# A change to a kernel

A Trainium2 kernel in raw Bass. Each change is traced through the code before it is run; then its result is given, and at the end why.

## The inputs

From the reference program:

~~~python
D_MODEL = 1024
BATCH = 1
SEQ = 512
DEPTH = 1
HEAD_DIM = 64
FOX_HEADS = 8
SWA_Q_HEADS = 8
SWA_KV_HEADS = 2
SWA_GROUP = SWA_Q_HEADS // SWA_KV_HEADS
WINDOW = 128
Q_BLOCK = 128
ROPE_THETA = 10000.0
D_FF = -(-8 * D_MODEL // (3 * 256)) * 256
DEEPNORM_ALPHA = (2 * DEPTH) ** 0.25
DEEPNORM_BETA = (8 * DEPTH) ** -0.25
LN_EPS = 1e-5
FOX_W = FOX_HEADS * HEAD_DIM
SWA_QW = SWA_Q_HEADS * HEAD_DIM
SWA_KVW = SWA_KV_HEADS * HEAD_DIM
IN_COLS = 3 * FOX_W + FOX_HEADS + SWA_QW + 2 * SWA_KVW + 2 * D_MODEL
kernel_name = "fox_swa_sink_gated_hybrid_deepnorm"
_drawn_inputs = setup_inputs
def setup_inputs(seed: int = 0) -> dict:
    key = jax.random.key(seed)
    ks = jax.random.split(key, 16)
    L = DEPTH
    nrm = jax.random.normal
    x = nrm(ks[0], (BATCH, SEQ, D_MODEL), jnp.float32)
    col_scale = jnp.concatenate([
        jnp.ones((2 * FOX_W,), jnp.float32),
        jnp.full((FOX_W,), DEEPNORM_BETA, jnp.float32),
        jnp.ones((FOX_HEADS + SWA_QW + SWA_KVW,), jnp.float32),
        jnp.full((SWA_KVW,), DEEPNORM_BETA, jnp.float32),
        jnp.ones((2 * D_MODEL,), jnp.float32)])
    w_in = nrm(ks[1], (L, D_MODEL, IN_COLS), jnp.float32) * (D_MODEL ** -0.5) * col_scale
    b_forget = 1.0 + 0.1 * nrm(ks[2], (L, FOX_HEADS), jnp.float32)
    attn_sinks = 0.5 * nrm(ks[3], (L, SWA_Q_HEADS), jnp.float32)
    w_o_fox = nrm(ks[4], (L, FOX_W, D_MODEL), jnp.float32) * (FOX_W ** -0.5)
    w_o_swa = nrm(ks[5], (L, SWA_QW, D_MODEL), jnp.float32) * (SWA_QW ** -0.5)
    w_out = nrm(ks[6], (L, D_MODEL, D_MODEL), jnp.float32) * (D_MODEL ** -0.5) * DEEPNORM_BETA
    ln1_g = 1.0 + 0.02 * nrm(ks[7], (L, D_MODEL), jnp.float32)
    ln1_b = 0.02 * nrm(ks[8], (L, D_MODEL), jnp.float32)
    w_gate = nrm(ks[9], (L, D_MODEL, D_FF), jnp.float32) * (D_MODEL ** -0.5)
    w_up = nrm(ks[10], (L, D_MODEL, D_FF), jnp.float32) * (D_MODEL ** -0.5)
    w_down = nrm(ks[11], (L, D_FF, D_MODEL), jnp.float32) * (D_FF ** -0.5) * DEEPNORM_BETA
    ln2_g = 1.0 + 0.02 * nrm(ks[12], (L, D_MODEL), jnp.float32)
    ln2_b = 0.02 * nrm(ks[13], (L, D_MODEL), jnp.float32)
    return {"x": x, "w_in": w_in, "b_forget": b_forget, "attn_sinks": attn_sinks,
            "w_o_fox": w_o_fox, "w_o_swa": w_o_swa, "w_out": w_out,
            "ln1_g": ln1_g, "ln1_b": ln1_b, "w_gate": w_gate, "w_up": w_up,
            "w_down": w_down, "ln2_g": ln2_g, "ln2_b": ln2_b}
def setup_inputs(seed=0):
    import zlib
    import numpy as np
    out = dict(_drawn_inputs(seed))
    spreads = {}
    factors = {'b_forget': 64.0,
     'attn_sinks': 31.676,
     'ln1_g': 2.756,
     'ln1_b': 2.87,
     'ln2_g': 8.362,
     'ln2_b': 7.942}
    for name, (base, spread) in spreads.items():
        noise = np.random.default_rng([zlib.crc32(name.encode()), seed]).standard_normal(out[name].shape)
        drawn = base * np.exp(spread * noise) if base else spread * noise
        out[name] = __import__('jax').numpy.asarray(drawn.astype(out[name].dtype))
    for name, factor in factors.items():
        out[name] = (out[name] * factor).astype(out[name].dtype)
    return out
~~~

## The kernel

This version passes the check below. Parts that the changes do not touch are left out, as marked.

~~~python
from contextlib import ExitStack
import numpy as np
import concourse.bass as bass
from concourse import mybir
ALU = mybir.AluOpType
ACT = mybir.ActivationFunctionType
F32 = mybir.dt.float32
F32R = mybir.dt.float32r
BF16 = mybir.dt.bfloat16
AX_X = mybir.AxisListType.X
P = 128
SEQ = 512
D = 1024
D_FF = 2816
HD = 64
HEADS = 8
FOX_W = HEADS * HD
KV_W = 2 * HD
# ... lines 19 to 22 left out
TB = SEQ // P
KC = D // P
FT = D_FF // P
N_QS = (0, 1, 4, 5)
N_VK = (2, 3)
N_QF = 6
N_KF = 10
N_V = 14
N_G = 18
# ... lines 32 to 46 stand in the diff
PAIRS = FT // 2
PARTS = 6
A11, A21, A12, A22, D5, S6 = range(PARTS)
S7, S3 = A21, D5
W11, W12, W22, W21 = range(4)
T1, T3, T2, T4 = range(4)
BX, BY, BZ = 4, 6, 2
PRODUCTS = ((D5, True, T1, BZ, True), (A11, False, W11, BX, True), (S3, False, W22, BZ, False),
            (S6, True, T2, BX, False), (A12, False, W21, BY, True), (S7, True, T3, BX, False),
            (A22, True, T4, BX, False))
M5, M1, M3, M6, M2, M7, M4 = range(len(PRODUCTS))
ITEMS = len(PRODUCTS) * PAIRS
RING = 8
DN_RAW = 4
# ... lines 61 to 67 left out
VK_BANKS = slice(1, 5)
K_BANK = 7
C_BANK = 0
V_BANKS = (2, 3, 4, 7)
# ... lines 72 to 77 stand in the diff
    return [a for a in range(UNITS) if unit_step(a) + stage == n]
def proj_bank(n):
    if n in N_QS:
# ... lines 81 to 96 left out
def half(g):
    return slice(g * HD, (g + 1) * HD)
def bias_rows(g):
    return slice((1 - g) * HD, (1 - g) * HD + 32)
# ... lines 101 to 111 stand in the diff
        def at(name, kb, shape, dt=F32):
            return nc.alloc_sbuf_tensor_at(name, shape, dt, offset=base + int(kb * 1024))
        def sem(name):
            return ctx.enter_context(nc.semaphore(name))
        xh = at("xh", 0, [P, KC, SEQ], F32R)
# ... lines 117 to 128 stand in the diff
        kl_s = at("kl_s", 52, [P, SEQ], F32R)
        v_s = at("v_s", 54, [P, TB, 2, 2 * HD], F32R)
        rope1 = [at("rope1_even", 58, [P, SEQ]), at("rope1_odd", 134, [P, SEQ])]
        rope2 = at("rope2", 60, [P, SEQ])
        rope3 = at("rope3", 62, [P, SEQ])
        gates = at("gates", 32, [P, KC, 2, SEQ])
        hTh = at("hTh", 32, [P, KC, SEQ], F32R)
        hTl = at("hTl", 48, [P, KC, SEQ], F32R)
# ... lines 137 to 146 left out
        parts = at("parts", 80, [P, PAIRS, PARTS * 2 * P])
# ... lines 148 to 154 left out
        mt1 = at("mt1", 136, [P, SEQ])
        mt2 = at("mt2", 138, [P, SEQ])
        mg = at("mg", 140, [P, 2, SEQ])
# ... lines 158 to 164 stand in the diff
        bias_l32 = at("bias_l32", 191.5, [32, SEQ])
        tri = at("tri", 195.5, [P, P])
        ones = at("ones", 196, [P, P])
        stack = at("stack", 196.5, [P, TB, 64])
# ... lines 169 to 188 left out
        tw = nc.dram_tensor("tw", (PAIRS, 4, P, 512), F32, kind="Internal").ap()
        ps = ctx.enter_context(nc.psum_tensor("ps", [P, 8, 512], F32))
# ... lines 191 to 195 left out
        slab_landed = [sem(f"slab_landed{r}") for r in range(RAW)]
        cs_landed = sem("cs_landed")
        cs_tok_landed = sem("cs_tok_landed")
        late_landed = [sem(f"late_landed{k}") for k in range(len(LATE))]
# ... lines 200 to 207 left out
        hi_ready = sem("hi_ready")
        lo_ready = sem("lo_ready")
        slab_done = sem("slab_done")
# ... lines 211 to 268 left out
        ln_left = sem("ln_left")
        ln_right = sem("ln_right")
        hT_done = sem("hT_done")
# ... lines 272 to 281 stand in the diff
        item_hi = sem("item_hi")
        item_ready = sem("item_ready")
        item_done = sem("item_done")
# ... lines 285 to 287 left out
        def slot(ring, n, width=D):
            start = slot_start(n)
            return ring[:, start:start + width]
        def slot_start(n):
            return 2 * D + KC // 2 * VK_W if n == N_VK[1] else n % SPL * D
        def raw_of(n):
            if n < FIRST:
                return first_raw[:, n, 0:width_of(n)]
            return raw[:, (n % RAW) * D:(n % RAW + 1) * D]
        def ready(n):
            return n + 1 if n < N_FF else n + 1 - len(LATE)
        def landed_count(n):
            late = sum(m % RAW == n % RAW for m in LATE if m < n)
            return 16 * ((n - FIRST) // RAW + 1 - late)
        def width_of(n):
            return KC // 2 * VK_W if n in N_VK else D
        def item_part(e):
            p, i = divmod(e, PAIRS)
            return parts[:, i, PRODUCTS[p][0] * 2 * P:(PRODUCTS[p][0] + 1) * 2 * P]
        def item_raw(e):
            return raw[:, e % DN_RAW * 512:(e % DN_RAW + 1) * 512]
        def item_slot(ring, e):
            return ring[:, item_offset(e):item_offset(e) + 512]
        block = ctx.enter_context(nc.Block())
        @block.sync
        def _(sp):
            def load(n):
                if n < FIRST:
                    src = vk_slabs[n - N_VK[0]]
                    sp.dma_start(first_raw[:, n, 0:width_of(n)], src).then_inc(first_landed[n], 16)
                else:
                    sp.dma_start(raw[:, (n % RAW) * D:(n % RAW + 1) * D], slabs[n - 2])\
                        .then_inc(slab_landed[n % RAW], 16)
            for c in range(KC):
                sp.dma_start(x_raw[:, c, :], xT[c]).then_inc(x_landed[c], 16)
# ... lines 323 to 327 left out
            sp.dma_start(cs[:, :, :], rope).then_inc(cs_landed, 16)
            for n in range(2, FIRST + RAW):
                load(n)
                if n == 2:
                    sp.dma_start(cs_tok[:, :, :, :], rope_tok).then_inc(cs_tok_landed, 16)
            def load_ring(first, end):
                with sp.Fori(0, (end - first) // RAW) as i:
                    for r in range(RAW):
                        n = first + r
                        sp.wait_ge(lo_ready, i * RAW + ready(n) - RAW)
                        sp.dma_start(raw[:, (n % RAW) * D:(n % RAW + 1) * D],
                                     slabs[bass.ds(i * RAW + (n - 2), 1)].rearrange("a p n -> (a p) n"))\
                            .then_inc(slab_landed[n % RAW], 16)
            load_ring(FIRST + RAW, N_FF - len(LATE))
            for k in range(len(LATE)):
                n = N_FF - len(LATE) + k
                sp.wait_ge(lo_ready, ready(n) - RAW)
                load(n)
# ... lines 346 to 360 stand in the diff
                for q in range(2):
                    sp.wait_ge((ln_left, ln_right)[q], TB + t + 1)
                    cols = slice(512 * q, 512 * q + 512)
                    sp.dma_start(out[t * P:(t + 1) * P, cols], res[:, t, cols]).then_inc(out_landed, 16)
            sp.wait_ge(out_landed, 16 * 2 * TB)
        @block.gpsimd
        def _(pool):
# ... lines 368 to 370 left out
            pool.memset(stack[:, :, :], 1.0).then_inc(consts_made, 1)
# ... lines 372 to 384 left out
            pool.dma_start(sel_sb[:, :], sel).then_inc(small_landed, 16)
            pool.dma_start(bf_sb[:, :], b_forget.partition_broadcast(P)).then_inc(small_landed, 16)
            pool.dma_start(sink_sb[:, :], sinks.partition_broadcast(P)).then_inc(small_landed, 16)
            for k in range(len(N_QS)):
                pool.wait_ge(rope_rot, k + 1)
                if k == 0:
                    pool.wait_ge(cs_landed, 16)
# ... lines 392 to 397 stand in the diff
            pool.dma_start(ln1p[:, 1, :], ln1_b.partition_broadcast(P)).then_inc(res_landed, 16)
            def right_half(k):
                r = res[:, k % TB, D // 2:D]
                b = (ln1p, ln2p)[k // TB][:, 1, D // 2:D]
# ... lines 402 to 442 stand in the diff
                pool.tensor_tensor(part(i, S3), part(i, S6), part(i, A12), ALU.add).then_inc(s3_made, 1)
            pool.wait_ge(ln2_landed, 32)
            pool.wait_ge(ln_right, RIGHT_BY_POOL[-1])
            right_half(RIGHT_BY_POOL[-1])
        @block.scalar
        def _(act):
            def slab_hi(n):
                if n < FIRST:
                    act.wait_ge(first_landed[n], 16)
                else:
                    act.wait_ge(slab_landed[n % RAW], landed_count(n))
                    act.wait_ge(slab_done, n - SPL + 1)
                act.activation(slot(sh, n, width_of(n)), raw_of(n), ACT.Copy).then_inc(hi_ready, 1)
            def late_slab_hi(k):
                act.wait_ge(late_landed[k], 16)
                act.activation(late_sh[:, k, :], late_raw[:, k, :], ACT.Copy).then_inc(late_hi, 1)
            def rope_rotate(n, k):
                b = proj_bank(n)
                act.wait_ge(slab_done, n + 1)
# ... lines 462 to 562 left out
            def h_hi(t):
                act.wait_ge(hT_done, t + 1)
                for q in range(2):
                    src = ps[:, WOUT_BANKS[t][q], :].rearrange("p (c k) -> p c k", c=4)
# ... lines 567 to 584 left out
            for n in range(1, N_WOUT + KC - WOUT_TAIL + 1):
# ... lines 586 to 617 left out
                    if n == m + 1 + (k >= 2):
                        rope_split(m, k)
                if N_WO < n <= N_WOUT:
# ... lines 621 to 678 stand in the diff
                    if e == M7 * PAIRS + RING + 5 * (k - TB):
                        rstd_root(k)
# ... lines 681 to 684 left out
        def _(dve):
            def slab_lo(n):
                dve.wait_ge(hi_ready, ready(n))
                w = width_of(n)
                dve.tensor_tensor(slot(sl, n, w), raw_of(n), slot(sh, n, w).bitcast(F32),
                                  ALU.subtract).then_inc(lo_ready, 1)
            def late_slab_lo(k):
                dve.wait_ge(late_hi, k + 1)
                low(late_sl[:, k, :], late_raw[:, k, :], late_sh[:, k, :]).then_inc(late_lo, 1)
            def low(dst, src, hi):
                return dve.tensor_tensor(dst, src, hi.bitcast(F32), ALU.subtract)
            def rope_cosine(n, k):
                dve.wait_ge(slab_done, n + 1)
# ... lines 698 to 701 left out
                dve.scalar_tensor_tensor(out=rope1[k % 2][:, :], in0=ps[:, proj_bank(n), :],
                                         scalar=SCALE, in1=cs[:, 0, :],
                                         op0=ALU.mult, op1=ALU.mult).then_inc(rope_cos, 1)
            def rope_add(k):
                dve.wait_ge(rope_sin, k + 1)
                dve.wait_ge(rope_cos, k + 1)
                dve.tensor_tensor(rope1[k % 2][:, :], rope1[k % 2][:, :], rope3[:, :], ALU.add).then_inc(rope_sum, 1)
# ... lines 709 to 855 left out
            def take_o(a):
                j, g = unit_place(a)
                dst = o_s if a < 8 else o_f
# ... lines 859 to 917 left out
            def root_end(k):
                _, _, r, y = (rstd[:, k % 2, q:q + 1] for q in range(4))
# ... lines 920 to 947 left out
            def to_variance(t):
                first, second = residual(t, 0), residual(t, 1)
                statistics(t, 0, first)
                variance(t, statistics(t, 1, second))
            def h_lo(t):
                tok = slice(t * P, (t + 1) * P)
                for q in range(2):
                    dve.wait_ge(hT_hi, 2 * t + q + 1)
                    src = ps[:, WOUT_BANKS[t][q], :].rearrange("p (c q) -> p c q", c=4)
# ... lines 957 to 1028 left out
            scale_both(2)
            to_variance(3)
            centre_both(3)
# ... lines 1032 to 1060 stand in the diff
                if before:
                    dve.wait_ge(bank_taken, before)
                else:
# ... lines 1064 to 1071 left out
            def take_bank(p, b):
# ... lines 1073 to 1084 left out
                else:
                    into_residual(2 + b, 0, BX + b, ALU.add, 0)
            def take_product(p):
                dve.wait_ge(item_done, PAIRS * (p + 1))
                for b in range(2):
                    take_bank(p, b)
# ... lines 1091 to 1101 stand in the diff
                    take_product(e // PAIRS - 1)
                if e == M4 * PAIRS + 3:
                    dve.wait_ge(block0_done, 1)
                    take_bank(M7, 0)
                    dve.wait_ge(item_done, PAIRS * (M7 + 1))
# ... lines 1107 to 1130 left out
            dve.wait_ge(item_done, ITEMS)
# ... lines 1132 to 1136 left out
        def _(pe):
# ... lines 1138 to 1201 left out
            def values(a):
                _, g = unit_place(a)
# ... lines 1204 to 1206 left out
                for kb, (col, w) in enumerate(key_regions(a)):
                    v = v_s[:, kb, g, :] if a < 8 else v_f[:, kb, a - 8, :]
                    for part in (pth, ptl):
                        last = pe.matmul(ps[:, O_BANK, kb * P:kb * P + w], v, part[:, col:col + w],
                                         start=(kb == 0 and part is pth), stop=(kb == TB - 1 and part is ptl),
                                         skip_group_check=True)
                last.then_inc(pv_done, 1)
            def cumulative():
                pe.wait_ge(fg_dve, 14)
                pe.wait_ge(qk_taken, 8)
                pe.matmul(ps[:, C_BANK, 0:TB * HEADS], tri[:, :], fg[:, 9, :], start=True, stop=False,
                          skip_group_check=True)
# ... lines 1219 to 1250 left out
            def slab(n, between):
# ... lines 1252 to 1255 left out
                if n in N_VK:
                    for t in range(TB):
                        dst = ps[:, VK_BANKS.start + t, 0:VK_W]
# ... lines 1259 to 1286 left out
            def first_slabs():
                for c in range(KC):
                    for n in range(2):
                        dst = ps[:, proj_bank(n), :]
# ... lines 1291 to 1332 left out
            def by_blocks(n0, first, count, lhs, banks, slab_wait, hook, signal_slabs):
                end = first + count - 1
                for t in range(TB):
# ... lines 1336 to 1339 left out
                    for c, q in order:
# ... lines 1341 to 1345 left out
                        if signal_slabs and t == TB - 1:
                            if q == 1:
                                last.then_inc(slab_done, 1)
                        elif c == end:
                            last.then_inc(block_done, 1)
            for c in range(KC - WOUT_TAIL):
                n = N_WOUT + c
                pe.wait_ge(lo_ready, n + 1)
# ... lines 1354 to 1361 left out
                last.then_inc(slab_done, 1)
            def turn_h(t):
# ... lines 1364 to 1368 left out
                last.then_inc(hT_done, 1)
            def wait_wout(c):
                pe.wait_ge(lo_ready, N_WOUT + c + 1)
# ... lines 1372 to 1377 left out
            by_blocks(N_WOUT, KC - WOUT_TAIL, WOUT_TAIL, merged, WOUT_BANKS, wait_wout, between_wout, True)
            def ff_slab(n, f, w, tokens, signal):
                for c in range(KC):
                    last = mm3(ps[:, FF_BANKS[f % 2][w], tokens], *cut(n, c * P, (c + 1) * P),
                               hTh[:, c, tokens], hTl[:, c, tokens], start=(c == 0), stop=(c == KC - 1))
                if signal:
                    last.then_inc(slab_done, 1)
# ... lines 1385 to 1390 stand in the diff
                elif r == 2:
                    turn_h(3)
# ... lines 1393 to 1405 stand in the diff
                dst = ps[:, bank + b, :]
                tok = slice(b * P, (b + 1) * P)
                lh, ll = ah[:, e % RING, tok], al[:, e % RING, tok]
                rh, rl = item_slot(sh, e), item_slot(sl, e)
                start, stop = first and i == 0, i == PAIRS - 1
# ... lines 1411 to 1417 stand in the diff
                    elif p == M2:
                        pe.wait_ge(ff_done, FT)
                    elif p == M7:
# ... lines 1421 to 1426 left out
                if b == 1:
                    last.then_inc(item_done, 1)
# ... lines 1429 to 1456 left out
def lay_out_slabs(w_in, w_o_fox, w_o_swa, w_out, w_gate, w_up, w_down):
    cols = np.cumsum([FOX_W, FOX_W, FOX_W, HEADS, FOX_W, KV_W, KV_W, D, D])
    qf, kf, vf, fl, qs, ks, vs, gf, gs = np.split(w_in, cols[:-1], axis=1)
    def by_columns(w):
        n = w.shape[1] // P
        return w.reshape(KC, P, n, P).transpose(2, 1, 0, 3).reshape(n, P, D)
    qs = qs.reshape(D, 2, 4, HD).transpose(0, 2, 1, 3).reshape(D, FOX_W)
    os_ = w_o_swa.reshape(2, 4, HD, D).transpose(1, 0, 2, 3).reshape(FOX_W, D)
    qs = by_columns(qs)
    v = vf.reshape(4, 2, P, FOX_W).transpose(0, 2, 1, 3).reshape(4, P, D)
    gates = np.stack([by_columns(gf), by_columns(gs)], axis=1).reshape(16, P, D)
# ... lines 1468 to 1489 stand in the diff
        "sel": head_selector(),
        "b_forget": np.ascontiguousarray(a["b_forget"][0]),
        "sinks": np.ascontiguousarray(a["attn_sinks"][0]),
        "ln1_g": np.ascontiguousarray(a["ln1_g"][0]),
# ... lines 1494 to 1504 left out
~~~

## The check

Each version is built for the chip and then run in the instruction-level simulator with its race detector on. The run must end, and the outputs must be finite and agree with the reference within bounds. A version can fail by a data race, a semaphore race, a deadlock, NaN or inf, wrong values, a read of memory that it has not written, or a refusal by the build. The simulator fills memory that was never written with NaN and refuses most reads of bytes that still belong to an earlier tile.

## Change 1, to the kernel above

~~~diff
--- before.py
+++ after.py
@@ -32,15 +32,15 @@
 N_WO = 34
 N_WOUT = 42
 N_FF = 50
-N_DN = N_FF + 2 * FT
-SLABS = N_DN
+FF_PLAIN = 2
+N_SEVEN = FT - FF_PLAIN
 VK_W = 2 * KV_W + HEADS
 FIRST = 4
 HALF_AFTER = (0, 3)
 RAW = 2
 SPL = 4
 AHEAD = SPL - 1
-LATE = tuple(range(N_FF, N_FF + 4))
+LATE = tuple(range(N_FF, N_FF + 2 * FF_PLAIN))
 LATE_STEP = N_WOUT + 1
 PART = (slice(0, D // 2), slice(D // 2, D))
 WOUT_TAIL = 4
@@ -72,6 +72,16 @@
 O_BANK = 1
 WOUT_BANKS = ((6, 7), (0, 1), (2, 3), (4, 5))
 FF_BANKS = ((6, 7), (0, 1))
+P1, P5, P6, P2, P7, P3, P4 = range(1, 8)
+SEVEN = 7
+X_BANK = (2, 4)
+YZ_BANK = (3, 5)
+HALF = SEQ // 2
+V5, V6, V7 = range(3)
+RAW_A11, RAW_S1, RAW_S3, RAW_A12, RAW_A22, RAW_BLOCKS = range(6)
+W_SLOT = {P1: 0, P5: 1, P6: 2, P7: 3, P2: 4, P3: 5, P4: 6}
+SPLITS = ((RAW_A11, 0, 2, P5), (RAW_S1, 2, 1, P6), (RAW_S3, 3, 2, P7), (RAW_A12, 5, 2, P4))
+ITEM_SLOT = (7, 0, 1, 2, 4, 3, 5, 6)
 def unit_step(a):
     return 6 + a if a < 8 else 19 + a - 8
 def units_at(n, stage):
@@ -101,11 +111,11 @@
 def zero_rows(g):
     return slice((1 - g) * HD + 32, (1 - g) * HD + HD)
 def item_offset(e):
-    return (N_DN + e // 2) % SPL * D + e % 2 * 512
+    return ITEM_SLOT[e % RING] * 512
 def unit_place(a):
     u = a % 8
     return u // 2, u % 2
-def program(nc, xT, x, slabs, vk_slabs, wdn, rope, rope_tok, sel, b_forget, sinks, ln1_g, ln1_b, ln2_g, ln2_b, out):
+def program(nc, xT, x, slabs, vk_slabs, gu, wdn, rope, rope_tok, sel, b_forget, sinks, ln1_g, ln1_b, ln2_g, ln2_b, out):
     ctx = ExitStack()
     with ctx:
         base = -(-nc.sbuf_base // 64) * 64
@@ -117,12 +127,13 @@
         xl = at("xl", 16, [P, KC, SEQ], F32R)
         mh = at("mh", 0, [P, KC, SEQ], F32R)
         ml = at("ml", 16, [P, KC, SEQ], F32R)
-        stage = at("stage", 0, [P, 4, 512])
-        tsum = at("tsum", 8, [P, 4, 512])
+        vt = at("vt", 0, [P, 3, 2, KC // 2, HALF], F32R)
         ah = at("ah", 0, [P, RING, 2 * P], F32R)
         al = at("al", 8, [P, RING, 2 * P], F32R)
-        sg = at("sg", 16, [P, 2, SEQ])
-        ln2p = at("ln2p", 20, [P, 2, D])
+        sg = at("sg", 24, [P, 2, SEQ])
+        zt = at("zt", 28, [P, 2, HALF])
+        up2 = at("up2", 30, [P, 2, HALF])
+        ln2p = at("ln2p", 32, [P, 2, D])
         x_raw = at("x_raw", 32, [P, KC, SEQ])
         q_s = at("q_s", 32, [P, HEADS, SEQ], F32R)
         kh_s = at("kh_s", 48, [P, 2, SEQ], F32R)
@@ -158,7 +169,9 @@
         late_sh = at("late_sh", 88, [P, len(LATE), D], F32R)
         late_sl = at("late_sl", 104, [P, len(LATE), D], F32R)
         late_raw = at("late_raw", 120, [P, len(LATE), D])
+        hT_f = at("hT_f", 120, [P, KC, SEQ])
         raw = at("raw", 151, [P, RAW * D])
+        raw_f = [at("raw_f_even", 149, [P, RAW_BLOCKS, 512]), at("raw_f_odd", 191.5, [P, RAW_BLOCKS, 512])]
         sh = at("sh", 159, [P, SPL * D + 64], F32R)
         sl = at("sl", 175.25, [P, SPL * D + 64], F32R)
         cs = at("cs", 191.5, [P, 2, SEQ])
@@ -272,10 +285,26 @@
         hT_hi = sem("hT_hi")
         hT_ready = sem("hT_ready")
         silu_done = sem("silu_done")
+        hT_kept = sem("hT_kept")
+        v_sum = sem("v_sum")
+        v_hi_made = sem("v_hi_made")
+        v_lo_made = sem("v_lo_made")
+        column_landed = [sem(f"column_landed{r}") for r in range(2)]
+        s13_made = [sem(f"s13_made{r}") for r in range(2)]
+        s2_made = sem("s2_made")
+        s4_made = sem("s4_made")
+        split_hi = sem("split_hi")
+        split_lo = sem("split_lo")
+        product_done = sem("product_done")
+        x_kept = sem("x_kept")
+        z_kept = sem("z_kept")
+        up2_made = sem("up2_made")
+        gate_made = sem("gate_made")
         ff_done = sem("ff_done")
-        stage_landed = sem("stage_landed")
-        t_summed = sem("t_summed")
-        t_stored = sem("t_stored")
+        t_copied = sem("t_copied")
+        t_first = sem("t_first")
+        t_second = sem("t_second")
+        t_made = sem("t_made")
         part_made = sem("part_made")
         s3_made = sem("s3_made")
         item_landed = [sem(f"item_landed{r}") for r in range(DN_RAW)]
@@ -346,15 +375,21 @@
                 if k == 0:
                     sp.wait_ge(slab_done, N_WOUT)
                 sp.dma_start(late_raw[:, k, :], slabs[LATE[k] - 2]).then_inc(late_landed[k], 16)
-            load_ring(LATE[-1] + 1, SLABS)
+            for k in range(N_SEVEN):
+                if k == 0:
+                    sp.wait_ge(lo_ready, N_FF)
+                elif k == 1:
+                    sp.wait_ge(hT_done, TB)
+                else:
+                    sp.wait_ge(split_lo, 4 * (k - 1))
+                sp.dma_start(raw_f[k % 2][:, :, :], gu[k][:, 0:RAW_BLOCKS, :]).then_inc(column_landed[k % 2], 16)
             for e in range(ITEMS):
                 p, i = divmod(e, PAIRS)
                 _, summed, w, _, _ = PRODUCTS[p]
                 if e == 0:
-                    sp.wait_ge(t_stored, 16 * PAIRS)
-                if e < DN_RAW:
-                    sp.wait_ge(lo_ready, ready(N_DN - 2) + e // 2)
-                else:
+                    sp.wait_ge(t_made, 16 * PAIRS)
+                    sp.wait_ge(split_lo, 4 * (N_SEVEN - 1))
+                if e >= DN_RAW:
                     sp.wait_ge(item_ready, e - DN_RAW + 1)
                 sp.dma_start(item_raw(e), (tw if summed else wdn)[i, w]).then_inc(item_landed[e % DN_RAW], 16)
             for t in range(TB):
@@ -392,6 +427,23 @@
                 else:
                     pool.wait_ge(rope_sum, k)
                 pool.tensor_tensor(rope3[:, :], rope2[:, :], cs[:, 1, :], ALU.mult).then_inc(rope_sin, 1)
+            def flat(a):
+                return a.rearrange("q (a b) n -> q a (b n)", b=2)
+            def t_sums(i):
+                pool.dma_start(flat(tw[i]), flat(wdn[i])).then_inc(t_copied, 16)
+                pool.wait_ge(t_copied, 16 * (i + 1))
+                pool.dma_start(flat(tw[i, T1:T3 + 1]), flat(wdn[i, W12:W22 + 1]), accum_op=ALU.add,
+                               max_dma_last_dim=4096).then_inc(t_first, 16)
+                pool.wait_ge(t_first, 16 * (i + 1))
+                pool.dma_start(flat(tw[i, T2:T2 + 1]), flat(tw[i, T1:T1 + 1]), accum_op=ALU.add,
+                               max_dma_last_dim=4096).then_inc(t_second, 16)
+                pool.wait_ge(t_second, 16 * (i + 1))
+                pool.dma_start(flat(tw[i, T4:T4 + 1]), flat(tw[i, T2:T2 + 1]), accum_op=ALU.add,
+                               max_dma_last_dim=4096).then_inc(t_made, 16)
+            T_FIRST = 7
+            pool.wait_ge(slab_done, N_QF)
+            for i in range(T_FIRST):
+                t_sums(i)
             pool.wait_ge(pv_done, UNITS)
             pool.dma_start(res[:, :, :], x.rearrange("(t p) d -> p t d", p=P)).then_inc(res_landed, 16)
             pool.dma_start(ln1p[:, 0, :], ln1_g.partition_broadcast(P)).then_inc(res_landed, 16)
@@ -402,41 +454,19 @@
                 pool.wait_ge(ln_scaled, RIGHT_BY_POOL.index(k) + 1)
                 pool.tensor_tensor(r, r, b, ALU.add).then_inc(ln_right, 1)
             pool.wait_ge(res_landed, 48)
+            for i in range(T_FIRST, PAIRS):
+                t_sums(i)
             for k in RIGHT_BY_POOL[:-1]:
                 right_half(k)
-            pool.wait_ge(slab_done, N_FF)
+            for k in range(N_SEVEN):
+                pool.wait_ge(column_landed[k % 2], 16 * (k // 2 + 1))
+                pool.dma_start(raw_f[k % 2][:, RAW_S1:RAW_S3 + 1, :], gu[k][:, RAW_BLOCKS:, :], accum_op=ALU.add)\
+                    .then_inc(s13_made[k % 2], 16)
+            pool.wait_ge(product_done, SEVEN * N_SEVEN)
             pool.dma_start(ln2p[:, 0, :], ln2_g.partition_broadcast(P)).then_inc(ln2_landed, 16)
             pool.dma_start(ln2p[:, 1, :], ln2_b.partition_broadcast(P)).then_inc(ln2_landed, 16)
-            def load_stage(i):
-                pool.dma_start(stage[:, :, :], wdn[i].rearrange("q p n -> p q n")).then_inc(stage_landed, 16)
-            def weight_sums(i):
-                pool.wait_ge(stage_landed, 16 * (i + 1))
-                if i:
-                    pool.wait_ge(t_stored, 16 * i)
-                pool.tensor_tensor(tsum[:, T1:T3 + 1, :], stage[:, W11:W12 + 1, :], stage[:, W12:W22 + 1, :], ALU.add)\
-                    .then_inc(t_summed, 1)
-                pool.wait_ge(t_summed, 3 * i + 1)
-                pool.tensor_tensor(tsum[:, T2, :], tsum[:, T1, :], stage[:, W22, :], ALU.add).then_inc(t_summed, 1)
-                pool.wait_ge(t_summed, 3 * i + 2)
-                pool.tensor_tensor(tsum[:, T4, :], tsum[:, T2, :], stage[:, W21, :], ALU.add).then_inc(t_summed, 1)
-                pool.wait_ge(t_summed, 3 * i + 3)
-                pool.dma_start(tw[i].rearrange("q p n -> p q n"), tsum[:, :, :]).then_inc(t_stored, 16)
-                if i + 1 < PAIRS:
-                    load_stage(i + 1)
             def part(i, k):
                 return parts[:, i, k * 2 * P:(k + 1) * 2 * P]
-            def hidden_sums(i):
-                pool.wait_ge(ff_done, 2 * i + 2)
-                pool.tensor_tensor(part(i, D5), part(i, A21), part(i, A22), ALU.subtract).then_inc(part_made, 1)
-                pool.wait_ge(part_made, 3 * i + 1)
-                pool.tensor_tensor(part(i, S6), part(i, D5), part(i, A11), ALU.subtract).then_inc(part_made, 1)
-                pool.tensor_tensor(part(i, S7), part(i, A11), part(i, A21), ALU.subtract).then_inc(part_made, 1)
-            load_stage(0)
-            weight_sums(0)
-            for i in range(PAIRS):
-                if i + 1 < PAIRS:
-                    weight_sums(i + 1)
-                hidden_sums(i)
             pool.wait_ge(part_made, 3 * PAIRS)
             for i in range(PAIRS):
                 pool.wait_ge(item_ready, M5 * PAIRS + i + 1)
@@ -621,58 +651,109 @@
                     m = n - 1 - N_WO
                     act.wait_ge(merge_sum, m + 1)
                     act.activation(mh[:, m, :], mg[:, m % 2, :], ACT.Copy).then_inc(merge_hi, 1)
+            def keep_h(t, q):
+                src = ps[:, WOUT_BANKS[t][q], :].rearrange("p (c k) -> p c k", c=4)
+                act.activation(hT_f[:, 4 * q:4 * q + 4, t * P:(t + 1) * P], src, ACT.Copy).then_inc(hT_kept, 1)
+            def silu(f):
+                if f < FF_PLAIN:
+                    act.wait_ge(slab_done, N_FF + 2 * f + 1)
+                    act.activation(sg[:, f % 2, :], ps[:, FF_BANKS[f % 2][0], :], ACT.Silu).then_inc(silu_done, 1)
+                else:
+                    act.wait_ge(gate_made, f - FF_PLAIN + 1)
+                    act.activation(sg[:, f % 2, :], sg[:, f % 2, :], ACT.Silu).then_inc(silu_done, 1)
+            def v_hi_of(j, src, dst):
+                act.wait_ge(v_sum, j)
+                act.activation(dst, src, ACT.Copy).then_inc(v_hi_made, 1)
+            def column_hi(k, u):
+                first, at_slot, blocks, user = SPLITS[u]
+                if u == 0:
+                    act.wait_ge(s13_made[k % 2], 16 * (k // 2 + 1))
+                elif u == 1:
+                    act.wait_ge(s2_made, k + 1)
+                elif u == 3:
+                    act.wait_ge(s4_made, k + 1)
+                if k:
+                    act.wait_ge(product_done, SEVEN * (k - 1) + user)
+                elif u == 0:
+                    act.wait_ge(slab_done, N_FF)
+                act.activation(sh[:, 512 * at_slot:512 * (at_slot + blocks)],
+                               raw_f[k % 2][:, first:first + blocks, :].rearrange("p b n -> p (b n)"), ACT.Copy)\
+                    .then_inc(split_hi, 1)
+            def keep_x(k, q):
+                if q == 0:
+                    act.wait_ge(ff_done, k + 1)
+                act.wait_ge(product_done, SEVEN * k + (P6 if q else P1))
+                act.activation(sg[:, k % 2, q * HALF:(q + 1) * HALF], ps[:, X_BANK[k % 2], 0:HALF], ACT.Copy)\
+                    .then_inc(x_kept, 1)
+            def keep_z(k):
+                act.wait_ge(product_done, SEVEN * k + P5)
+                if k >= 2:
+                    act.wait_ge(up2_made, k - 1)
+                act.activation(zt[:, k % 2, :], ps[:, YZ_BANK[k % 2], HALF:SEQ], ACT.Copy).then_inc(z_kept, 1)
+            def item_split(e):
+                p, i = divmod(e, PAIRS)
+                if p == M5:
+                    act.wait_ge(part_made, 3 * i + 1)
+                if e == M1 * PAIRS:
+                    act.wait_ge(part_made, 3 * PAIRS)
+                if p == M3:
+                    act.wait_ge(s3_made, i + 1)
+                if e == 0:
+                    act.wait_ge(product_done, SEVEN * (N_SEVEN - 1) + P5)
+                elif e < RING:
+                    act.wait_ge(product_done, SEVEN * (N_SEVEN - 1) + max(e, P5))
+                else:
+                    act.wait_ge(item_done, e - RING + 1)
+                act.activation(ah[:, e % RING, :], item_part(e), ACT.Copy)
+                act.wait_ge(item_landed[e % DN_RAW], 16 * (e // DN_RAW + 1))
+                act.activation(item_slot(sh, e), item_raw(e), ACT.Copy).then_inc(item_hi, 1)
             for k in range(2):
                 rstd_root(k)
                 scale_right(k)
             h_hi(0)
             rstd_root(2)
             h_hi(1)
+            keep_h(0, 0)
             scale_right(2)
+            keep_h(0, 1)
             rstd_root(3)
+            keep_h(1, 0)
+            keep_h(1, 1)
+            column_hi(0, 0)
             h_hi(2)
             h_hi(3)
-            def silu(f):
-                act.wait_ge(slab_done, N_FF + 2 * f + 1)
-                act.activation(sg[:, f % 2, :], ps[:, FF_BANKS[f % 2][0], :], ACT.Silu).then_inc(silu_done, 1)
-            for r in range(4):
-                if r % 2:
-                    silu(r // 2)
-                slab_hi(N_FF + r + 4)
-            with act.Fori(1, FT // 2 - 1) as i:
-                for r in range(4):
-                    m = N_FF + r + AHEAD + 1
-                    if r % 2:
-                        fi = r // 2
-                        act.wait_ge(slab_done, i * 4 + (N_FF + r))
-                        act.wait_ge(ff_done, i * 2 + (fi - 1))
-                        act.activation(sg[:, fi, :], ps[:, FF_BANKS[fi][0], :], ACT.Silu).then_inc(silu_done, 1)
-                    act.wait_ge(slab_landed[m % RAW], i * (16 * 4 // RAW) + landed_count(m))
-                    act.wait_ge(slab_done, i * 4 + (m - SPL + 1))
-                    act.activation(slot(sh, m), raw_of(m), ACT.Copy).then_inc(hi_ready, 1)
-            def item_split(e):
-                p, i = divmod(e, PAIRS)
-                if e == 0:
-                    act.wait_ge(t_stored, 16 * PAIRS)
-                if p == M5:
-                    act.wait_ge(part_made, 3 * i + 1)
-                if e == M1 * PAIRS:
-                    act.wait_ge(part_made, 3 * PAIRS)
-                if p == M3:
-                    act.wait_ge(s3_made, i + 1)
-                if e < RING:
-                    act.wait_ge(slab_done, N_DN - SPL + 1 + e // 2)
-                else:
-                    act.wait_ge(item_done, e - RING + 1)
-                act.activation(ah[:, e % RING, :], item_part(e), ACT.Copy)
-                act.wait_ge(item_landed[e % DN_RAW], 16 * (e // DN_RAW + 1))
-                act.activation(item_slot(sh, e), item_raw(e), ACT.Copy).then_inc(item_hi, 1)
-            for r in range(4):
-                if r % 2:
-                    f = FT - 2 + r // 2
-                    act.wait_ge(ff_done, f - 1)
-                    silu(f)
-                item_split(2 * r)
-                item_split(2 * r + 1)
+            for t in (2, 3):
+                for q in range(2):
+                    keep_h(t, q)
+            v_hi_of(1, hT_f[:, 0:4, 0:HALF], vt[:, V5, 0, :, :])
+            v_hi_of(3, hT_f[:, 4:8, HALF:SEQ], vt[:, V6, 0, :, :])
+            silu(0)
+            column_hi(0, 1)
+            v_hi_of(3, hT_f[:, 0:4, HALF:SEQ], vt[:, V7, 0, :, :])
+            column_hi(0, 2)
+            act.wait_ge(slab_done, N_FF + 2 * FF_PLAIN)
+            v_hi_of(4, hT_f[:, 4:8, 0:HALF], hTh[:, 0:4, HALF:SEQ])
+            silu(1)
+            for k in range(N_SEVEN - 1):
+                column_hi(k, 3)
+                keep_x(k, 0)
+                keep_z(k)
+                column_hi(k + 1, 0)
+                keep_x(k, 1)
+                column_hi(k + 1, 1)
+                column_hi(k + 1, 2)
+                silu(k + FF_PLAIN)
+            k = N_SEVEN - 1
+            column_hi(k, 3)
+            keep_x(k, 0)
+            keep_z(k)
+            item_split(0)
+            keep_x(k, 1)
+            for e in range(1, 6):
+                item_split(e)
+            silu(FT - 1)
+            item_split(6)
+            item_split(7)
             for e in range(RING, ITEMS):
                 item_split(e)
                 for k in (TB, TB + 1):
@@ -1032,29 +1113,79 @@
             scale_both(3)
             h_lo(2)
             h_lo(3)
+            def v_sums(j):
+                b11, b12 = hT_f[:, 0:4, 0:HALF], hT_f[:, 0:4, HALF:SEQ]
+                b21, b22 = hT_f[:, 4:8, 0:HALF], hT_f[:, 4:8, HALF:SEQ]
+                if j == 0:
+                    dve.wait_ge(hT_kept, 2 * TB)
+                    dve.tensor_tensor(b11, b11, b12, ALU.subtract).then_inc(v_sum, 1)
+                elif j == 1:
+                    dve.wait_ge(v_sum, 1)
+                    dve.tensor_tensor(b12, b22, b12, ALU.subtract).then_inc(v_sum, 1)
+                elif j == 2:
+                    dve.wait_ge(v_sum, 2)
+                    dve.scalar_tensor_tensor(out=b22, in0=b11, scalar=-1.0, in1=b22, op0=ALU.mult,
+                                             op1=ALU.subtract).then_inc(v_sum, 1)
+                else:
+                    dve.wait_ge(v_sum, 3)
+                    dve.scalar_tensor_tensor(out=b21, in0=b22, scalar=-1.0, in1=b21, op0=ALU.mult,
+                                             op1=ALU.subtract).then_inc(v_sum, 1)
+            def v_low(j, src, hi, lo):
+                dve.wait_ge(v_hi_made, j)
+                low(lo, src, hi).then_inc(v_lo_made, 1)
+            def column_lo(k, u):
+                first, at_slot, blocks, _ = SPLITS[u]
+                dve.wait_ge(split_hi, 4 * k + u + 1)
+                cols = slice(512 * at_slot, 512 * (at_slot + blocks))
+                low(sl[:, cols], raw_f[k % 2][:, first:first + blocks, :].rearrange("p b n -> p (b n)"), sh[:, cols])\
+                    .then_inc(split_lo, 1)
+            def s2(k):
+                r = raw_f[k % 2]
+                dve.wait_ge(split_lo, 4 * k + 1)
+                dve.tensor_tensor(r[:, RAW_S1, :], r[:, RAW_S1, :], r[:, RAW_A11, :], ALU.add).then_inc(s2_made, 1)
+            def s4(k):
+                r = raw_f[k % 2]
+                dve.wait_ge(split_lo, 4 * k + 3)
+                dve.wait_ge(s2_made, k + 1)
+                dve.tensor_tensor(r[:, RAW_A12, :], r[:, RAW_S1, :], r[:, RAW_A12, :], ALU.add).then_inc(s4_made, 1)
+            def up_right(k):
+                dve.wait_ge(product_done, SEVEN * k + P7)
+                dve.wait_ge(z_kept, k + 1)
+                if k >= 2:
+                    dve.wait_ge(ff_done, k + 1)
+                dve.tensor_tensor(up2[:, k % 2, :], zt[:, k % 2, :], ps[:, X_BANK[k % 2], 0:HALF], ALU.add)\
+                    .then_inc(up2_made, 1)
+            def gate(k):
+                dve.wait_ge(product_done, SEVEN * k + P3)
+                dve.wait_ge(x_kept, 2 * k + 2)
+                dve.tensor_tensor(sg[:, k % 2, :], sg[:, k % 2, :], ps[:, YZ_BANK[k % 2], :], ALU.add)\
+                    .then_inc(gate_made, 1)
             def hidden(f):
                 dve.wait_ge(silu_done, f + 1)
-                dve.wait_ge(slab_done, N_FF + 2 * f + 2)
-                dve.tensor_tensor(parts[:, f // 2, 512 * (f % 2):512 * (f % 2) + 512], sg[:, f % 2, :],
-                                  ps[:, FF_BANKS[f % 2][1], :], ALU.mult).then_inc(ff_done, 1)
-            for r in range(4):
-                if r % 2:
-                    hidden(r // 2)
-                slab_lo(N_FF + r + 4)
-            with dve.Fori(1, FT // 2 - 1) as i:
-                for r in range(4):
-                    m = N_FF + r + AHEAD + 1
-                    if r % 2:
-                        fi = r // 2
-                        dve.wait_ge(silu_done, i * 2 + (fi + 1))
-                        dve.wait_ge(slab_done, i * 4 + (N_FF + r + 1))
-                        dve.tensor_tensor(parts[:, bass.ds(i, 1), 512 * fi:512 * fi + 512], sg[:, fi:fi + 1, :],
-                                          ps[:, FF_BANKS[fi][1]:FF_BANKS[fi][1] + 1, :], ALU.mult)\
-                            .then_inc(ff_done, 1)
-                    dve.wait_ge(hi_ready, i * 4 + ready(m))
-                    low(slot(sl, m), raw_of(m), slot(sh, m)).then_inc(lo_ready, 1)
+                h = parts[:, f // 2, 512 * (f % 2):512 * (f % 2) + 512]
+                if f < FF_PLAIN:
+                    dve.wait_ge(slab_done, N_FF + 2 * f + 2)
+                    dve.tensor_tensor(h, sg[:, f % 2, :], ps[:, FF_BANKS[f % 2][1], :], ALU.mult).then_inc(ff_done, 1)
+                else:
+                    k = f - FF_PLAIN
+                    dve.wait_ge(up2_made, k + 1)
+                    dve.scalar_tensor_tensor(out=h[:, HALF:SEQ], in0=up2[:, k % 2, :], scalar=-1.0,
+                                             in1=sg[:, k % 2, HALF:SEQ], op0=ALU.mult, op1=ALU.mult)
+                    dve.wait_ge(product_done, SEVEN * k + P4)
+                    dve.scalar_tensor_tensor(out=h[:, 0:HALF], in0=ps[:, X_BANK[k % 2], 0:HALF], scalar=-1.0,
+                                             in1=sg[:, k % 2, 0:HALF], op0=ALU.mult, op1=ALU.mult).then_inc(ff_done, 1)
+            def part(i, k):
+                return parts[:, i, k * 2 * P:(k + 1) * 2 * P]
+            def hidden_sums(i):
+                dve.wait_ge(ff_done, 2 * i + 2)
+                dve.tensor_tensor(part(i, D5), part(i, A21), part(i, A22), ALU.subtract).then_inc(part_made, 1)
+                dve.wait_ge(part_made, 3 * i + 1)
+                dve.tensor_tensor(part(i, S6), part(i, D5), part(i, A11), ALU.subtract).then_inc(part_made, 1)
+                dve.tensor_tensor(part(i, S7), part(i, A11), part(i, A21), ALU.subtract).then_inc(part_made, 1)
             def item_low(e):
                 dve.wait_ge(item_hi, e + 1)
+                if e == 0:
+                    dve.wait_ge(product_done, SEVEN * (N_SEVEN - 1) + P6)
                 low(al[:, e % RING, :], item_part(e), ah[:, e % RING, :])
                 low(item_slot(sl, e), item_raw(e), item_slot(sh, e)).then_inc(item_ready, 1)
             def into_residual(t, q, bank, sign, before):
@@ -1091,11 +1222,49 @@
             def taken_statistics(k, q, n):
                 dve.wait_ge(bank_taken, n)
                 return signal(dve.bn_stats(stats[:, k % 2, 6 * q:6 * q + 6], res[:, k % TB, columns(q)]))
-            for r in range(4):
-                if r % 2:
-                    hidden(FT - 2 + r // 2)
-                item_low(2 * r)
-                item_low(2 * r + 1)
+            column_lo(0, 0)
+            v_sums(0)
+            v_sums(1)
+            v_sums(2)
+            v_low(1, hT_f[:, 0:4, 0:HALF], vt[:, V5, 0, :, :], vt[:, V5, 1, :, :])
+            v_sums(3)
+            s2(0)
+            v_low(2, hT_f[:, 4:8, HALF:SEQ], vt[:, V6, 0, :, :], vt[:, V6, 1, :, :])
+            hidden(0)
+            column_lo(0, 1)
+            v_low(3, hT_f[:, 0:4, HALF:SEQ], vt[:, V7, 0, :, :], vt[:, V7, 1, :, :])
+            column_lo(0, 2)
+            s4(0)
+            hidden(1)
+            v_low(4, hT_f[:, 4:8, 0:HALF], hTh[:, 0:4, HALF:SEQ], hTl[:, 0:4, HALF:SEQ])
+            for k in range(N_SEVEN - 1):
+                if k:
+                    hidden(k + FF_PLAIN - 1)
+                column_lo(k, 3)
+                column_lo(k + 1, 0)
+                s2(k + 1)
+                if k % 2 == 0:
+                    hidden_sums(k // 2)
+                column_lo(k + 1, 1)
+                up_right(k)
+                column_lo(k + 1, 2)
+                gate(k)
+                s4(k + 1)
+            k = N_SEVEN - 1
+            hidden(FT - 2)
+            column_lo(k, 3)
+            for e in range(2):
+                item_low(e)
+            up_right(k)
+            item_low(2)
+            item_low(3)
+            gate(k)
+            item_low(4)
+            item_low(5)
+            hidden(FT - 1)
+            hidden_sums(PAIRS - 1)
+            item_low(6)
+            item_low(7)
             for e in range(RING, ITEMS):
                 item_low(e)
                 if e <= M7 * PAIRS + RING - 2 and e % PAIRS == RING - 2 and e > PAIRS:
@@ -1385,6 +1554,7 @@
             pe.wait_ge(hT_ready, 2)
             for r in range(4):
                 pe.wait_ge(late_lo, r + 1)
+                pe.wait_ge(hT_kept, r + 1)
                 ff_slab(N_FF + r, r // 2, r % 2, slice(0, 2 * P), False)
                 if r == 0:
                     turn_h(2)
@@ -1393,13 +1563,48 @@
             pe.wait_ge(hT_ready, 4)
             for r in range(4):
                 ff_slab(N_FF + r, r // 2, r % 2, slice(2 * P, SEQ), True)
-            with pe.Fori(1, FT // 2) as i:
-                for r in range(4):
-                    n = N_FF + r
-                    pe.wait_ge(lo_ready, i * 4 + ready(n))
-                    if r % 2 == 0:
-                        pe.wait_ge(ff_done, i * 2 + (r // 2 - 1))
-                    ff_slab(n + SPL, r // 2, r % 2, slice(0, SEQ), True)
+            left, right = slice(0, HALF), slice(HALF, SEQ)
+            upper, lower = slice(0, KC // 2), slice(KC // 2, KC)
+            def product(p, bank, cols, bh, bl, start):
+                for c in range(KC // 2):
+                    w = slice(W_SLOT[p] * 512 + c * P, W_SLOT[p] * 512 + (c + 1) * P)
+                    dst = ps[:, bank, cols]
+                    pe.matmul(dst, sh[:, w], bh[:, c, :], start=start and c == 0, stop=False, skip_group_check=True)
+                    pe.matmul(dst, sl[:, w], bh[:, c, :], start=False, stop=False, skip_group_check=True)
+                    last = pe.matmul(dst, sh[:, w], bl[:, c, :], start=False, stop=c == KC // 2 - 1,
+                                     skip_group_check=True)
+                last.then_inc(product_done, 1)
+            def column(i, r, first):
+                x, yz = X_BANK[r], YZ_BANK[r]
+                pe.wait_ge(split_lo, i * 8 + (4 * r + 1))
+                pe.wait_ge(ff_done, i * 2 + (r + 1))
+                product(P1, x, left, hTh[:, upper, left], hTl[:, upper, left], True)
+                if first:
+                    pe.wait_ge(v_lo_made, 1)
+                product(P5, yz, right, vt[:, V5, 0, :, :], vt[:, V5, 1, :, :], True)
+                pe.wait_ge(split_lo, i * 8 + (4 * r + 2))
+                pe.wait_ge(x_kept, i * 4 + (2 * r + 1))
+                if first:
+                    pe.wait_ge(v_lo_made, 2)
+                product(P6, x, left, vt[:, V6, 0, :, :], vt[:, V6, 1, :, :], False)
+                pe.wait_ge(split_lo, i * 8 + (4 * r + 3))
+                product(P2, yz, left, hTh[:, lower, left], hTl[:, lower, left], False)
+                pe.wait_ge(x_kept, i * 4 + (2 * r + 2))
+                if first:
+                    pe.wait_ge(v_lo_made, 3)
+                product(P7, x, left, vt[:, V7, 0, :, :], vt[:, V7, 1, :, :], False)
+                pe.wait_ge(split_lo, i * 8 + (4 * r + 4))
+                pe.wait_ge(z_kept, i * 2 + (r + 1))
+                product(P3, yz, right, hTh[:, lower, right], hTl[:, lower, right], False)
+                pe.wait_ge(up2_made, i * 2 + (r + 1))
+                if first:
+                    pe.wait_ge(v_lo_made, 4)
+                product(P4, x, left, hTh[:, upper, right], hTl[:, upper, right], False)
+            for r in range(2):
+                column(0, r, r == 0)
+            with pe.Fori(1, N_SEVEN // 2) as i:
+                for r in range(2):
+                    column(i, r, False)
             def item(p, i, b):
                 e = p * PAIRS + i
                 _, _, _, bank, first = PRODUCTS[p]
@@ -1411,7 +1616,11 @@
                 if b == 0:
                     pe.wait_ge(item_ready, e + 1)
                 if i == 0:
-                    if p == M3:
+                    if p == M5:
+                        pe.wait_ge(ff_done, FT - 1)
+                    elif p == M1:
+                        pe.wait_ge(ff_done, FT)
+                    elif p == M3:
                         pe.wait_ge(bank_taken, 1 + b)
                     elif p == M6:
                         pe.wait_ge(bank_taken, 3 + b)
@@ -1468,22 +1677,26 @@
     wo = by_columns(np.concatenate([w_o_fox, os_]))
     ff = np.stack([by_columns(w_gate), by_columns(w_up)], axis=1).reshape(2 * FT, P, D)
     slabs = np.concatenate([qs, by_columns(qf), by_columns(kf), v, gates, wo,
-                            w_out.reshape(KC, P, D), ff])
+                            w_out.reshape(KC, P, D), ff[0:2 * FF_PLAIN]])
+    a11, a12 = (ff[2 * FF_PLAIN::2, :, q * 512:(q + 1) * 512] for q in range(2))
+    a21, a22 = (ff[2 * FF_PLAIN + 1::2, :, q * 512:(q + 1) * 512] for q in range(2))
+    gu = np.stack([a11, a22, a21, a12, a22, a21, a11], axis=2)
     vk = np.concatenate([vs, ks, fl], axis=1).reshape(2, KC // 2, P, VK_W).transpose(0, 2, 1, 3)
     vk = vk.reshape(2, P, KC // 2 * VK_W)
     halves = w_down.reshape(PAIRS, 2, P, 2, 512)
     wdn = np.stack([halves[:, 0, :, 0], halves[:, 0, :, 1], halves[:, 1, :, 1], halves[:, 1, :, 0]], axis=1)
-    return np.ascontiguousarray(slabs), np.ascontiguousarray(vk), np.ascontiguousarray(wdn)
+    return tuple(np.ascontiguousarray(a) for a in (slabs, vk, gu, wdn))
 def kernel(**inputs):
     import concourse.bacc as bacc
     from concourse.bass_utils import run_bass_kernel_spmd
     a = {k: np.asarray(v) for k, v in inputs.items()}
-    slabs, vk, wdn = lay_out_slabs(*(a[k][0] for k in ("w_in", "w_o_fox", "w_o_swa", "w_out", "w_gate", "w_up", "w_down")))
+    slabs, vk, gu, wdn = lay_out_slabs(*(a[k][0] for k in ("w_in", "w_o_fox", "w_o_swa", "w_out", "w_gate", "w_up", "w_down")))
     arrays = {
         "xT": np.ascontiguousarray(a["x"][0].T.reshape(KC, P, SEQ)),
         "x": np.ascontiguousarray(a["x"][0]),
         "slabs": slabs,
         "vk_slabs": vk,
+        "gu": gu,
         "wdn": wdn,
         "rope": rope_table(),
         "rope_tok": rope_table_by_token(),
~~~

### Trace

1. The diff in order.
 - Constants: `FF_PLAIN = 2`, `N_SEVEN = 20`, four late slabs, seven-product orders, banks (2,3) and (4,5), `ITEM_SLOT`.
 - SBUF: `vt`, `sg`, `zt`, `up2`, `ln2p`, `hT_f` and `raw_f`. Semaphores: about twenty new ones.
 - SP: loads `gu` columns and re-gates item loads.
 - Pool: `t_sums` by accumulating DMA, `s13_made`, and a later `ln2p` load. `hidden_sums` leaves this queue.
 - ACT: `keep_h`, `v_hi_of`, `column_hi`, `keep_x`, `keep_z`, `silu` and `item_split`.
 - DVE: `v_sums`, `s2`, `s4`, `up_right`, `gate`, `hidden`, `hidden_sums`.
 - PE: `column`, and waits on `hT_kept` and `ff_done`.
 - Host: the `gu` layout.

2. SBUF, in KiB from base. `vt` is 3·2·4·256·4 bytes = 24, so 0 to 24. `sg` is 24 to 28, `zt` 28 to 30, `up2` 30 to 32. `RAW_BLOCKS` is 5, so each `raw_f` is 10: even 149 to 159, ending where `sh` starts; odd 191.5 to 201.5. `hT_f` is 120 to 136. `parts` is 80 to 146. The occupants of 144 to 151 and of 197.5 to 201.5 are partly left out.

3. Is the algebra right? Take the up rows negated. `gu` stacks a11, a22, a21, a12, a22, then adds a21 and a11 onto blocks 1 and 2, giving a22+a21 = -S1 and a21+a11 = S3. `s2` gives a11+a21+a22 = -S2. `s4` adds that to a12, giving S4. `v_sums` gives b11-b12 = -T1, b22-b12 = T3, -(b11')-b22 = -T2, and then T2-b21 = T4. So P5 and P6 carry two cancelling signs, P7 none, and a22·T4 is minus P4. Bank x ends as P1+P6+P7-P4, the negated left up half. `up_right` adds P5, the negated right half. `hidden` multiplies both by -1.0. `gate` forms P1+P2 and P1+P6+P5+P3. Correct.

4. PSUM bits. P5 has `start=True` on the right half of yz. The Trainium skill's PSUM page says that this clears the bits of the whole bank, so P2 on the left with `start=False` overwrites, and P3 accumulates on the right. P1 starts x, and the rest add. Correct.

5. Weight slots. Split 0 fills slots 0 and 1 (P1, P5). Split 1 fills slot 2 (P6). Split 2 fills slots 3 and 4 (P7, P2), gated by P7=5, which covers P2=4. Split 3 fills 5 and 6 (P3, P4). `s2` waits `split_lo` 4k+1, after the original S1 is split; `s4` waits 4k+3, after the original A12 is split. ACT and DVE use the same split order, so `split_hi` 4k+u+1 is exact.

6. Raw columns. Load k waits `split_lo` 4(k-1). For k=2 that is 4, all of column 0; for k=19 it is 72, all of column 17. The accumulate waits `column_landed[k % 2]`, 16 for k=0 and 160 for k=18. One DMA per semaphore is outstanding, so the sharing hazard of the DMA page does not arise. Item loads overlap the even buffer and wait 76, the end of column 18.

7. `t_sums`. After the copy, tw is W11, W12, W22, W21. Adding wdn[1:3] onto tw[0:2] gives T1 and T3. Then W22+T1 = T2 and W21+T2 = T4. Each dependent DMA waits for its predecessor's full count, and the item loads wait 176 = 16·11 on `t_made`. The flattened shapes match. Closed.

8. `hT_f` over `late_raw`: could `keep_h(0, 0)` overwrite unread late data? ACT reaches it after `h_hi(1)`, behind `hT_done` 2. The position of `late_slab_lo` on DVE is in omitted lines; nothing printed shows it late.

9. PE first trips. `ff_slab` r=0..3 writes banks 6, 7, 0, 1 and waits `hT_kept` 1, 2, 3, 4, matching `keep_h` (0,0), (0,1), (1,0), (1,1). Column 0 writes banks 2 and 3 after `ff_done` 1; `hidden(0)` follows `silu(0)`, issued after the last `keep_h` on ACT's FIFO queue. The DVE `h_lo` reads precede `hidden(0)`. Column 1 waits `ff_done` 2.

10. T4 goes into `hTh[:, 0:4, HALF:SEQ]`, the b12 place. The plain slabs still read it until `slab_done` 54, for which ACT waits. No product reads b12. The DVE low part follows `v_hi_made` 4, and P4 waits `v_lo_made` 4. `vt` over `mh` and `ml` is written after `hT_kept` 8, hence after `turn_h(3)` and the W_out matmuls.

11. The middle loop at k=5. `keep_x(5,0)` waits `ff_done` 6, which frees `sg[1]` from column 3. `keep_z` waits `up2_made` 4, freeing `zt[1]`. `up_right` waits `ff_done` 6 for `up2[1]`. PE in the loop at i=2, r=1 waits `split_lo` 21, `x_kept` 11, `z_kept` 6 and `up2_made` 6; these are 4k+1, 2k+1, k+1 and k+1. `gate(5)` waits P3 and `x_kept` 12. All agree.

12. Bank sharing: P2 writes the left of yz without waiting on `z_kept`, while `keep_z` reads its right. The bytes differ, but the PSUM page calls the same bank and quadrants at one time a collision. P6 stands between: it waits `x_kept` for `keep_x(k,0)`, directly before `keep_z` on ACT, and P6's twelve 256-column matmuls run before P2. In the steady order `keep_z` is over by then, yet no semaphore guarantees it. `keep_h` against `h_lo` is a similar pair of reads, not ordered but staggered by bank. This remains a risk, not a certain fault.

13. Deadlock at the start: ACT `column_hi(0,0)` stands before `h_hi(2)` and needs `s13_made`. That needs `lo_ready` 50 and the LN1 right halves on Pool. `rstd_root(3)` is already issued on ACT, and the printed DVE `scale_both(3)` precedes `column_lo(0,0)`. No cycle appears. Load 1 waits `hT_done` 4, which needs nothing from column 1.

14. The tail, k=19. Item 0 takes free slot 7. Items 1 to 7 take slots 0, 1, 2, 4, 3, 5, 6, gated at 133+2, 2, 3, 4, 5, 6, 7. `ah` covers V5, and item 0 waits P5. `al` covers V6, and `item_low(0)` waits P6. Item 4's load needs `item_ready` 1, met by `item_low(0)`. DVE `up_right` waits P7, whose `x_kept` 40 comes from `keep_x(19,1)` before item 1. P3, `gate`, `silu(21)`, P4 and `hidden(21)` follow without a cycle. M5 waits `ff_done` 21 for banks 2 and 3; M1 waits 22 for banks 4 and 5.

15. `hidden_sums(9)` runs at k=18, after `hidden(19)` makes `ff_done` 20; `hidden_sums(10)` runs after 22. The `part_made` counts of 3 per pair hold. The `ln2p` load over `hTh` waits `product_done` 140 = 7·20.

16. Legality. `scalar_tensor_tensor` takes at most one PSUM tensor. Pool touches no PSUM and issues the accumulating DMAs, as the DMA page requires. The products have 256 columns inside one bank. Float32r outputs are written by ACT and DVE.

17. The changed code is consistent in values, counts and reuse. The riskiest new access is the P3 write over the bytes that `keep_z` reads, closed by `pe.wait_ge(z_kept, i * 2 + (r + 1))`. What is left is the same-bank overlap of step 12 and the omitted residents under `raw_f` and `hT_f`. The forecast is a pass.

Verdict before the run: it passes the check (chance of passing: 77 in 100).

### Result

The version failed with a data race.

~~~text
PsumBankConflict: PSUM bank conflict (core 0): Activation READ(ps) and the earlier DVE READ(ps) both use PSUM bank 6, partitions 0-31, and nothing orders them: the earlier instruction is DVE instruction #439 and engine Activation is only synchronized with DVE instructions through #438.
Prior Instruction I-2876 : DVE TensorTensor wait:S[hT_hi]>=1 out=[dt.float32r@hTl_71_set:[[4096, 128], [512, 4], [1, 128]]] in=[dt.float32@ps_set+3072:[[4096, 128], [1, 512]], dt.float32@hTh_70_set:[[4096, 128], [512, 4], [1, 128]]] op=AluOpType.subtract 
Current Instruction I-1235 : ACT Activation out=[dt.float32@hT_f_96_set:[[4096, 128], [512, 4], [1, 128]]] in=[dt.float32@ps_set+3072:[[4096, 128], [1, 512]], 0, 1, 0] func=ActivationFunctionType.Copy  update:S[hT_kept]++1
~~~

## Trying a fix

Step 12 named both pairs. `keep_h(0, 0)` (ACT, I-1235) reads bank 6 beside `h_lo(0)` (DVE, I-2876, #439); ACT is synchronized only through #438. `keep_h` needs `hT_ready`, likely counted per `h_lo`; P2 needs `z_kept` before writing beside `keep_z`.

~~~diff
--- before.py
+++ after.py
@@ -653,4 +653,5 @@
                     act.activation(mh[:, m, :], mg[:, m % 2, :], ACT.Copy).then_inc(merge_hi, 1)
             def keep_h(t, q):
+                act.wait_ge(hT_ready, t + 1)
                 src = ps[:, WOUT_BANKS[t][q], :].rearrange("p (c k) -> p c k", c=4)
                 act.activation(hT_f[:, 4 * q:4 * q + 4, t * P:(t + 1) * P], src, ACT.Copy).then_inc(hT_kept, 1)
@@ -1589,4 +1590,5 @@
                 product(P6, x, left, vt[:, V6, 0, :, :], vt[:, V6, 1, :, :], False)
                 pe.wait_ge(split_lo, i * 8 + (4 * r + 3))
+                pe.wait_ge(z_kept, i * 2 + (r + 1))
                 product(P2, yz, left, hTh[:, lower, left], hTl[:, lower, left], False)
                 pe.wait_ge(x_kept, i * 4 + (2 * r + 2))
@@ -1595,5 +1597,4 @@
                 product(P7, x, left, vt[:, V7, 0, :, :], vt[:, V7, 1, :, :], False)
                 pe.wait_ge(split_lo, i * 8 + (4 * r + 4))
-                pe.wait_ge(z_kept, i * 2 + (r + 1))
                 product(P3, yz, right, hTh[:, lower, right], hTl[:, lower, right], False)
                 pe.wait_ge(up2_made, i * 2 + (r + 1))
~~~

`hT_ready` at `t + 1` should cover both DVE reads of block t, since PE waits 2 and 4 for two and four blocks. `h_hi(t)` precedes each wait on ACT, so no cycle appears. `keep_z` needs only P5 and an older `up2_made`, so P2 can wait for it. The remaining risks are an `hT_ready` increment in left-out lines and the hidden residents under `raw_f`, which the first fault may have masked. Chance of passing: 77 in 100.

The patched version passed the check.

The pass confirms the patch as a whole: `hT_ready` at `t + 1`, inferred from PE's waits because its increments stand in left-out lines, orders the copies; no chip run was made. The P2 move was not tested alone. "`keep_z` needs only P5 and an older `up2_made`" is too narrow: on ACT's queue it also follows `column_hi(k, 3)` and `keep_x(k, 0)`, neither of which waits for P2 of its column.

## Why change 1 failed

The deciding rule is on the Trainium skill's PSUM page: two engines on one bank and quadrant must be ordered, reads against reads included. Before the change ACT read these banks for the split only in `h_hi`, whose `hT_hi` count releases the DVE subtraction; the added copies came after that release with no wait of their own.

On a chip the same overlap would raise `PSUM_COLLISION` and mostly return wrong data to the colliding readers, so the missing order is a real hazard whenever the two reads coincide; whether they would on hardware was not run.

The trace in hindsight. Step 12 went wrong in its weighing. It saw "`keep_h` against `h_lo` is a similar pair of reads, not ordered but staggered by bank" and then filed it as "a risk, not a certain fault". The stagger was assumed, and expected timing was put in place of a semaphore. For t=0 and q=0 both functions address `WOUT_BANKS[0][0]`, and the printed `keep_h` body has no wait at all.

The step's other pair, P2's write to yz beside `keep_z`'s read, was likewise unordered: the failing version has `z_kept` only before P3. The patched version closes it by moving the wait, though no run showed that pair as a fault.

Step 17 ranks the hazards wrongly: the `z_kept` wait does close the P3 write, but P2 writes that bank earlier. It then lists the overlap of step 12 as left over and still forecasts a pass. Step 9 orders bank reuse against PE, but does not order the ACT copies against the DVE reads within banks 6, 7, 0 and 1.

To carry over. When a change adds an access to a PSUM bank, find the waits that order it against every other engine's access to the same bank and quadrant, reads included. An order that rests on expected duration counts as none.
